# A change to a kernel

A Trainium2 kernel in raw Bass. Each change is traced through the code before it is run; then its result is given, and at the end why.

## The inputs

From the reference program:

~~~python
D_MODEL = 1024
BATCH = 1
SEQ = 512
DEPTH = 2
N_MIXERS = 2
N_A_LAYERS = (DEPTH + 1) // 2
N_B_LAYERS = DEPTH // 2
CONV_KERNEL = 31
POOL_WINDOWS = (2, 4, 8, 16)
N_POOL_GROUPS = len(POOL_WINDOWS)
POOL_GROUP_DIM = D_MODEL // N_POOL_GROUPS
D_FF = ((8 * D_MODEL // 3 + 127) // 128) * 128
FFN_CONV_KERNEL = 3
RMS_EPS = 1e-6
LN_EPS = 1e-5
kernel_name = "hybrid_conformerconv_msnpool_convffn"
_drawn_inputs = setup_inputs
def setup_inputs(seed: int = 0) -> dict:
    key = jax.random.key(seed)
    ks = jax.random.split(key, 24)
    f32 = jnp.float32
    D, G, Cg = D_MODEL, N_POOL_GROUPS, POOL_GROUP_DIM
    nrm = lambda k, shape, sc: jax.random.normal(k, shape, f32) * sc
    gain = lambda k, shape: 1.0 + 0.05 * jax.random.normal(k, shape, f32)
    return {
        "x": jax.random.normal(ks[0], (BATCH, SEQ, D), f32),
        "norm_mix": gain(ks[1], (DEPTH, D)),
        "norm_ffn": gain(ks[2], (DEPTH, D)),
        "conv_w_pw1": nrm(ks[3], (N_A_LAYERS, D, 2 * D), D ** -0.5),
        "conv_b_pw1": nrm(ks[4], (N_A_LAYERS, 2 * D), 0.02),
        "conv_w_dw": nrm(ks[5], (N_A_LAYERS, CONV_KERNEL, D), CONV_KERNEL ** -0.5),
        "conv_b_dw": nrm(ks[6], (N_A_LAYERS, D), 0.02),
        "conv_ln_g": gain(ks[7], (N_A_LAYERS, D)),
        "conv_ln_b": nrm(ks[8], (N_A_LAYERS, D), 0.02),
        "conv_w_pw2": nrm(ks[9], (N_A_LAYERS, D, D), D ** -0.5),
        "conv_b_pw2": nrm(ks[10], (N_A_LAYERS, D), 0.02),
        "pool_w": nrm(ks[11], (N_B_LAYERS, G, Cg, Cg), Cg ** -0.5),
        "pool_b": nrm(ks[12], (N_B_LAYERS, D), 0.02),
        "pool_scale": gain(ks[13], (N_B_LAYERS, D)),
        "ffn_w_up": nrm(ks[14], (DEPTH, D, 2 * D_FF), D ** -0.5),
        "ffn_w_dw": nrm(ks[15], (DEPTH, FFN_CONV_KERNEL, D_FF), FFN_CONV_KERNEL ** -0.5),
        "ffn_b_dw": nrm(ks[16], (DEPTH, D_FF), 0.02),
        "ffn_w_down": nrm(ks[17], (DEPTH, D_FF, D), D_FF ** -0.5),
        "final_norm": gain(ks[18], (D,)),
    }
def setup_inputs(seed=0):
    import zlib
    import numpy as np
    out = dict(_drawn_inputs(seed))
    spreads = {}
    factors = {'conv_b_pw1': 4.253,
     'conv_ln_b': 5.035,
     'conv_b_pw2': 3.193,
     'pool_b': 4.289,
     'ffn_b_dw': 4.644}
    for name, (base, spread) in spreads.items():
        noise = np.random.default_rng([zlib.crc32(name.encode()), seed]).standard_normal(out[name].shape)
        drawn = base * np.exp(spread * noise) if base else spread * noise
        out[name] = __import__('jax').numpy.asarray(drawn.astype(out[name].dtype))
    for name, factor in factors.items():
        out[name] = (out[name] * factor).astype(out[name].dtype)
    return out
~~~

## The kernel

This version passes the check below. Parts that the changes do not touch are left out, as marked.

~~~python
import concourse.bass as bass
from concourse import mybir
from contextlib import ExitStack
P = 128
D = 1024
T = 512
FF = 2816
KD = D // P
KF = FF // P
UNIT = 8 * 2 * P
PART = UNIT // 4
PARTS = 4
# ... lines 13 to 17 left out
WINDOWS = (2, 4, 8, 16)
GROUP = D // len(WINDOWS)
BLOCKS = T // P
HT = T // 2
BAND = 3 * P
START = 16
BAND_COLS = len(WINDOWS) * (BAND + START)
# ... lines 25 to 27 left out
PW1_STEPS = 4
PW2_STEPS = 2
UP_STEPS = KF // 2
DOWN_STEPS = KD
PLAIN = 3
FAST = UP_STEPS - PLAIN
UNIT_HALF = UNIT // 2
KH = KD // 2
EARLY = 2 * PLAIN
LATE = KF - EARLY
LATE_GROUPS = {6: 4, 10: 8, 14: 12, 18: 14, 20: 16}
ORDER = (1, 5, 6, 3, 7, 2, 4)
PRODUCTS = len(ORDER)
PLACE = {product: n for n, product in enumerate(ORDER)}
RING = 4
TURNS = ((1, None), (5, None), (None, 0), (6, None), (None, 1), (3, None), (None, 2), (7, None), (None, 3),
         (2, None), (None, 4), (4, None), (None, 5), (None, 6), (None, 7))
MIXED = {5: 0, 6: 1, 7: 2, 4: 3}
# ... lines 46 to 52 left out
DRAINED_PW1, DRAINED_UP = 0, (PW1_STEPS, PW1_STEPS + PLAIN)
# ... lines 54 to 93 left out
def build(nc, x_in, vecs, ident_in, band_in, w_pw1, w_pw2, w_up, w_down, w_pool, out):
    f32, f32r = mybir.dt.float32, mybir.dt.float32r
    ALU, ACT = mybir.AluOpType, mybir.ActivationFunctionType
    MUL, ADD, SUB = ALU.mult, ALU.add, ALU.subtract
    ctx = ExitStack()
    with ctx:
        at = [nc.sbuf_base]
        def place(name, shape, dt, offset=None):
            size = 4
            for n in shape[1:]:
                size *= n
            size = (size + 31) // 32 * 32
            if offset is None:
                offset = at[0]
                at[0] += size
            return nc.alloc_sbuf_tensor_at(name, shape, dt, offset=offset)
# ... lines 110 to 123 left out
        U_HI = at[0]
        u_hi = place("u_hi", [P, EARLY, T], f32r)
        U_LO = at[0]
        u_lo = place("u_lo", [P, KF, T], f32r)
        u_sum = place("u_sum", [P, KF, T], f32, U_LO)
        SIDE_AT = at[0]
        late_hi = place("late_hi", [P, LATE, T], f32r)
        H_HI = at[0]
# ... lines 132 to 135 left out
        w_raw = [place(f"w_raw{s}", [P, UNIT], f32) for s in range(2)]
        RING_AT = at[0]
        w_hi, w_lo = [None, None], [None, None]
        for s in range(2):
            w_hi[s] = place(f"w_hi{s}", [P, UNIT], f32r)
            w_lo[s] = place(f"w_lo{s}", [P, UNIT], f32r)
        ring_hi = [place(f"ring_hi{n}", [P, KH, P], f32r, RING_AT + 4096 * n) for n in range(RING)]
        ring_lo = [place(f"ring_lo{n}", [P, KH, P], f32r, RING_AT + 4096 * n + 2048) for n in range(RING)]
        ring_sum = [place(f"ring_sum{n}", [P, KH, P], f32, RING_AT + 4096 * n + 2048) for n in range(RING)]
        rms = place("rms", [P, T], f32)
        sumsq = place("sumsq", [P, T], f32)
        sq = place("sq", [P, 2, T], f32)
        ACT_IN = at[0]
        act_in = place("act_in", [P, 2, 2 + T], f32)
# ... lines 150 to 157 stand in the diff
        as_is_whole = [place(f"as_is_whole{n}", [P, 2, 2, KH, HT], f32, SIDE_AT + 32768 + 16384 * n) for n in range(2)]
        first_two, fifth = sq[:, 0, :], sumsq[:, 0:HT]
        conv_out = place("conv_out", [P, KD, T], f32, U_HI)
        o = U_HI + KD * T * 4
        glu = place("glu", [P, 4, PAD + T + 2], f32, o)
# ... lines 163 to 169 left out
        assert at_stage + QUADS * (TP + LAG) * 4 <= U_HI + 2 * KF * T * 4
        stages = [place(f"stage{n}", [P, QUADS, TP + LAG], f32, spot) for n, spot in enumerate((at_stage, U_HI + KD * T * 4 + 13056))]
        stage = [stages[0], stages[0], stages[1], stages[0]]
        spots = (U_HI + 6 * T * 4, H_HI, H_HI + 4096, H_HI + 8192)
# ... lines 174 to 184 left out
        near_mean = near_r[:, :].bitcast(f32)
        minus = place("minus", [P, PHASES, P], f32r)
        side_sum, side_product = [conv_out[:, 4 + t, :] for t in range(2)], [conv_out[:, 3, :], sq[:, 1, :]]
        var_tok = place("var_tok", [P, BLOCKS], f32, Y_AT + 2048)
        delta_tok = place("delta_tok", [P, BLOCKS], f32, Y_AT + 2080)
# ... lines 190 to 202 stand in the diff
        def sems(name, n=2):
            return [sem(f"{name}{i}") for i in range(n)]
        par_loaded, ident_loaded, out_stored = sem("par_loaded"), sem("ident_loaded"), sem("out_stored")
        taps_loaded = sem("taps_loaded")
        x_loaded = sems("x_loaded", 5)
# ... lines 208 to 211 left out
        drained = sems("drained", 4)
# ... lines 213 to 235 left out
        u_rounded, u_split = sems("u_rounded"), sems("u_split")
# ... lines 237 to 241 left out
        corner_added, edge_added, gate_used = sem("corner_added"), sem("edge_added"), sems("gate_used")
        late_rounded, late_split = sem("late_rounded"), sem("late_split")
        h_scaled, mixed_added, mixed_rounded, mixed_split = sem("h_scaled"), sem("mixed_added"), sem("mixed_rounded"), sem("mixed_split")
        as_is_rounded, as_is_split = sem("as_is_rounded"), sem("as_is_split")
# ... lines 246 to 258 left out
        def as_f32(ap):
            return ap.bitcast(f32)
# ... lines 261 to 270 left out
        def step_of(layer, i):
            return FAST * layer + i - PLAIN
# ... lines 273 to 288 left out
        def _(sp):
            def load_x(n, first, last):
                sp.dma_start(x_res[:, first:last, :], x_in[:, first:last, :]).then_inc(x_loaded[n], 16)
# ... lines 292 to 304 left out
            def load_step(source, first, m, columns):
                for s in range(2):
                    sp.wait_ge(w_split[s], m)
                    sp.dma_start(w_raw[s][:, 0:columns], source[first + s]).then_inc(raw_loaded[s], 16)
# ... lines 309 to 321 left out
            for layer in range(DEPTH):
                if layer == 1:
                    for t in range(2):
                        sp.wait_ge(gate_used[t], FAST)
# ... lines 326 to 329 left out
                for i in range(PLAIN, UP_STEPS):
# ... lines 331 to 340 left out
                    for u in range(2):
# ... lines 342 to 345 left out
                        sp.dma_start(w_raw[u][:, UNIT_HALF:UNIT], w_up[source + u][:, UNIT_HALF:UNIT]).then_inc(far_loaded[u], 16)
# ... lines 347 to 352 left out
                    load_step(w_down, 2 * e + 2 * DOWN_STEPS * layer, M_DOWN[layer] + e, DOWN_UNIT)
            for h in range(2):
                for c in range(0, KD, 1 + h):
                    sp.wait_ge(out_ready, KD // 2 * h + c // 2 + 1)
                    sp.dma_start(out[:, c, h * HT:(h + 1) * HT], out_sb[:, c, h * HT:(h + 1) * HT]).then_inc(out_stored, 16)
# ... lines 358 to 367 stand in the diff
            nc.gpsimd.memset(ones[:, :], 1.0).then_inc(consts_set, 1)
            nc.gpsimd.memset(mean_w[:, :], NEAR_SCALE / D).then_inc(consts_set, 1)
            nc.gpsimd.memset(eps[:, 0:1], RMS_EPS).then_inc(consts_set, 1)
            nc.gpsimd.memset(eps[:, 1:2], LN_EPS).then_inc(consts_set, 1)
            nc.gpsimd.memset(act_in[:, :, 0:2], 0.0).then_inc(consts_set, 1)
# ... lines 373 to 382 left out
            for t in range(max(WINDOWS) - 1):
                nc.gpsimd.memset(inv_count[:, t:t + 1], 1.0 / (t + 1)).then_inc(consts_set, 1)
            def split(s, m):
                pool.wait_ge(w_rounded[s], m + 1)
                nc.gpsimd.tensor_tensor(w_lo[s][:, :], w_raw[s][:, :], as_f32(w_hi[s][:, :]), SUB).then_inc(w_split[s], 1)
            def split_even(n):
                pool.wait_ge(even_rounded, n + 1)
                nc.gpsimd.tensor_tensor(even_lo[:, n, :, :], by_phase(glu_even[:, n % 2, :]), as_f32(even_hi[:, n, :, :]), SUB).then_inc(even_split, 1)
            def build_lo(n):
                nc.gpsimd.tensor_tensor(block_lo[:, n * ENTRIES:(n + 1) * ENTRIES, :], quad_mask[:, :].unsqueeze(1).broadcast_to([P, ENTRIES, QUAD]),
                                        as_f32(tap_lo[:, n, :]).unsqueeze(2).broadcast_to([P, ENTRIES, QUAD]), MUL).then_inc(lo_built, 1)
# ... lines 394 to 400 left out
            nc.gpsimd.tensor_tensor(tap_lo[:, :, :], tap_pad[:, :, :, :].rearrange("p n i h -> p n (i h)"), as_f32(tap_hi[:, :, :]), SUB).then_inc(taps_split, 1)
# ... lines 402 to 431 left out
            for t in range(2):
                pool.wait_ge(side_added, 2 * (SIDE_TAPS - 2) + t + 1)
                nc.gpsimd.tensor_tensor(side_sum[t], side_sum[t], near_mean, SUB).then_inc(side_centred, 1)
            for c in range(3):
                nc.gpsimd.tensor_tensor(conv_out[:, c, :], conv_out[:, c, :], near_mean, SUB).then_inc(dev_early, 1)
# ... lines 437 to 447 left out
            add_square(3)
            add_parts(2)
            pool.wait_ge(conv_added, 3)
            nc.gpsimd.tensor_tensor(dev_sq[:, 6, :], conv_out[:, 6, :], conv_out[:, 6, :], MUL).then_inc(sixth_squared, 1)
# ... lines 452 to 459 stand in the diff
            nc.gpsimd.tensor_tensor(up_lo[:, :], w_raw[0][:, :], as_f32(up_hi[:, :]), SUB).then_inc(w_split[0], 1)
            plain = band[:, 0:len(WINDOWS) * BAND].rearrange("p (g c) -> p g c", g=len(WINDOWS))
# ... lines 462 to 469 stand in the diff
        @block.scalar
        def _(act):
            def round_unit(s, m, columns):
                act.wait_ge(raw_loaded[s], 16 * (m + 1))
                act.wait_ge(unit_done[s], m)
                nc.scalar.activation(w_hi[s][:, 0:columns], w_raw[s][:, 0:columns], ACT.Copy).then_inc(w_rounded[s], 1)
            def round_x(c, norm, s_index, t, hi=h_hi):
                act.wait_ge(summed, s_index)
                nc.scalar.activation(sq[:, t, :], chunk(x_res, c), ACT.Square).then_inc(squared, 1)
                if norm is not None:
                    nc.scalar.activation(chunk(hi, c), chunk(x_res, c), ACT.Copy, scale=col(norm, c)).then_inc(h_rounded, 1)
            def root(n):
                act.wait_ge(stat_mm, n + 1)
                nc.scalar.activation(rms[:, :], bank[BANK_SUM][:, :], ACT.Sqrt, scale=1.0 / D, bias=eps[:, 0:1]).then_inc(root_done, 1)
            act.wait_ge(consts_set, CONSTS)
            nc.scalar.activation(warm[:, :], eps[:, 0:1], ACT.Copy)
# ... lines 486 to 488 left out
            def round_in(c):
                act.wait_ge(x_loaded[(0, 1, 2, 2, 3, 3, 4, 4)[c]], 16)
                nc.scalar.activation(h_hi[:, c, :], x_res[:, c, :], ACT.Copy, scale=col("mix0", c)).then_inc(h_rounded, 1)
            def round_part(n):
                act.wait_ge(part_loaded[n] if n < PARTS - 1 else raw_loaded[0], 16)
                at_part = slice(n * PART, (n + 1) * PART)
                nc.scalar.activation(w_hi[0][:, at_part], w_raw[0][:, at_part], ACT.Copy).then_inc(part_rounded if n < PARTS - 1 else w_rounded[0], 1)
# ... lines 496 to 504 left out
            nc.scalar.activation(w_hi[1][:, :], w_raw[1][:, :], ACT.Copy).then_inc(w_rounded[1], 1)
# ... lines 506 to 511 left out
            def root_by_token(n, offset):
                nc.scalar.activation(root_tok[:, :], bank[BANK_SUM][:, 0:BLOCKS], ACT.Sqrt, scale=1.0 / D, bias=eps[:, offset:offset + 1]).then_inc(tok_root, 1)
            def read_spread(n, dst):
                act.wait_ge(spread_mm, n + 1)
                nc.scalar.activation(dst[:, :], bank[BANK_SUM][:, :], ACT.Copy).then_inc(spread_read, 1)
            def tap_columns():
                act.wait_ge(taps_loaded, 16)
                for n, c in enumerate(CONV_TILES):
                    for h in range(PARTS_OF_TAPS):
                        at, n_taps = COL["w_dw"] + c * TAPS + h * HALF_TAPS, min(HALF_TAPS, TAPS - h * HALF_TAPS)
                        nc.scalar.activation(tap_pad[:, n, 1:1 + n_taps, h], par[:, at:at + n_taps], ACT.Copy).then_inc(taps_copied, 1)
                act.wait_ge(ident_loaded, 16)
                for q in range(QUADS):
                    nc.scalar.activation(quad_mask[quad(q), :], ident[quad(q), quad(q)], ACT.Copy).then_inc(mask_set, 1)
                act.wait_ge(taps_copied, PARTS_OF_TAPS * len(CONV_TILES))
                act.wait_ge(mask_set, QUADS)
                nc.scalar.activation(tap_hi[:, :, :], tap_pad[:, :, :, :].rearrange("p n i h -> p n (i h)"), ACT.Copy).then_inc(taps_rounded, 1)
# ... lines 529 to 533 left out
            def set_bias(q):
                source = par[quad(q), COL["b_dw"]:COL["b_dw"] + KD].rearrange("p (a b) -> p a b", a=2)[:, :, 2:4]
                for p in range(PHASES):
                    nc.scalar.activation(bias_out[quad(PARTS_OF_TAPS * p), q, :].rearrange("p (a b) -> p a b", a=2), source, ACT.Copy).then_inc(bias_set, 1)
            def sigmoid(i):
                for t in range(2):
                    act.wait_ge(drained[2 + t], DRAINED_PW1 + i + 1)
                    nc.scalar.activation(gate[:, t, :], gate[:, t, :], ACT.Sigmoid, bias=col("b_pw1", KD + 2 * i + t)).then_inc(gate_ready[t], 1)
            def round_even(n):
                act.wait_ge(glu_done[n % 2], CONV_TILES[n] // 2 + 1)
                nc.scalar.activation(even_hi[:, n, :, :], by_phase(glu_even[:, n % 2, :]), ACT.Copy).then_inc(even_rounded, 1)
# ... lines 545 to 575 left out
            for k in range(SIDE_TAPS):
                for t in range(2):
# ... lines 578 to 582 left out
                    nc.scalar.activation(side_product[t] if k else side_sum[t], glu[:, 2 + t, at_tap:at_tap + T], ACT.Copy, scale=col("w_dw", (4 + t) * TAPS + at_tap)).then_inc(side_ready, 1)
# ... lines 584 to 587 left out
            nc.scalar.activation(near_r[:, :], bank[BANK_MEAN][:, :], ACT.Copy).then_inc(near_copied, 1)
# ... lines 589 to 608 left out
            nc.scalar.activation(delta_tok[:, :], bank[BANK_DEV][:, 0:T:P], ACT.Copy, scale=1.0 / D).then_inc(delta_copied, 1)
            nc.scalar.activation(var_tok[:, :], bank[BANK_DEV][:, 0:T:P], ACT.Square, scale=D ** -0.5).then_inc(mean_squared, 1)
            act.wait_ge(var_step, 2)
            nc.scalar.activation(bank[BANK_DEV_SQ][:, 0:T:P], bank[BANK_DEV_SQ][:, 0:T:P], ACT.Sqrt, scale=1.0 / D, bias=eps[:, 1:2]).then_inc(tok_root, 1)
            nc.scalar.activation(warm[:, :], eps[:, 0:1], ACT.Silu)
            def swish(c, tokens, n):
# ... lines 615 to 617 left out
                nc.scalar.activation(v_hi[:, c, tokens], conv_out[:, c, tokens], ACT.Copy).then_inc(v_rounded, 1)
            for half in range(2):
                swish(0, slice(half * HT, (half + 1) * HT), half + 1)
            for c in range(1, KD):
                swish(c, slice(0, T), c + 2)
            def pw2_step(j, next_m):
                for s in range(2):
                    for t in range(2):
                        c = 4 * j + 2 * s + t
                        act.wait_ge(x_updated, X_PW2 + c + 1)
                        round_x(c, "ffn0", S_PW2 + c, t, f_hi)
                    round_unit(s, next_m, UNIT)
# ... lines 630 to 636 left out
                nc.scalar.activation(y[:, t, :], y[:, t, :], ACT.Silu).then_inc(silu_done[t], 1)
            def plain_step(layer, i):
                m, f = M_UP[layer], DRAINED_UP[layer]
                if 0 < i < PLAIN - 1:
                    round_unit(0, m + i + 1, UNIT)
                for t in range(2):
                    act.wait_ge(drained[t], f + i + 1)
                    conv_middle(layer, i, t)
# ... lines 645 to 670 stand in the diff
                slot_free(act, layer, i, n)
                if product in (1, 2, 4):
                    act.wait_ge((near_loaded if product == 1 else far_loaded)[0], 16 * step)
                    source = raw_block(0 if product == 1 else 1, 1 if product == 4 else 0)
                else:
                    act.wait_ge({5: sum1, 6: sum2, 7: sum3, 3: sum4}[product], step)
                    source = ring_sum[slot][:, :, :]
                nc.scalar.activation(ring_hi[slot][:, :, :], source, ACT.Copy).then_inc(op_rounded, 1)
            def round_gate(layer, i, half):
                step, at_half = step_of(layer, i), slice(half * UNIT_HALF, (half + 1) * UNIT_HALF)
                act.wait_ge((far_loaded if half else near_loaded)[1], 16 * (step + 1))
                if i == PLAIN:
                    act.wait_ge(unit_done[1], M_UP[layer] + PLAIN)
                else:
                    act.wait_ge(gate_done, 2 * step - 1 + half)
                nc.scalar.activation(w_hi[1][:, at_half], w_raw[1][:, at_half], ACT.Copy).then_inc(gate_rounded, 1)
            def copy_first(layer, i):
                act.wait_ge(product_done, job(layer, i, PLACE[1]) + 1)
                if step_of(layer, i):
                    act.wait_ge(edge_added, step_of(layer, i))
                nc.scalar.activation(first_two[:, 0:HT], bank[BANK_LOW][:, 0:HT], ACT.Copy).then_inc(first_copied, 1)
            def copy_fifth(layer, i):
                act.wait_ge(product_done, job(layer, i, PLACE[5]) + 1)
                if step_of(layer, i):
                    act.wait_ge(corner_added, step_of(layer, i))
                nc.scalar.activation(fifth, bank[BANK_EDGE][:, HT:T], ACT.Copy).then_inc(fifth_copied, 1)
            def copy_second(layer, i):
                act.wait_ge(product_done, job(layer, i, PLACE[6]) + 1)
                nc.scalar.activation(first_two[:, HT:T], bank[BANK_LOW][:, 0:HT], ACT.Copy).then_inc(second_copied, 1)
            def copy_low(layer, i):
                act.wait_ge(product_done, job(layer, i, PLACE[4]) + 1)
                act.wait_ge(conv3_done[1], UP_STEPS * layer + i)
                nc.scalar.activation(act_in[:, 1, 2:2 + HT], bank[BANK_LOW][:, 0:HT], ACT.Copy).then_inc(low_copied, 1)
            def round_late(layer, c):
                act.wait_ge(product_done, job(layer, UP_STEPS - 1, PLACE[(5, 6, 7, 4)[c // 4]]) + 1)
                act.wait_ge(gate_used[c % 2], step_of(layer, (EARLY + c) // 2) + 1)
                nc.scalar.activation(late_hi[:, c, :], u_sum[:, EARLY + c, :], ACT.Copy).then_inc(late_rounded, 1)
            def fast_step(layer, i):
                last, after = i == UP_STEPS - 1, step_of(layer, i) + 1
                if i > PLAIN:
                    silu(layer, i - 1, 1)
                    round_gate(layer, i, 1)
                copy_first(layer, i)
                copy_fifth(layer, i)
                round_op(layer, i, PLACE[7])
                round_op(layer, i, PLACE[2])
                copy_second(layer, i)
                round_op(layer, i, PLACE[4])
# ... lines 719 to 721 left out
                else:
                    round_op(layer, i + 1, PLACE[1])
                    round_op(layer, i + 1, PLACE[5])
                    round_gate(layer, i + 1, 0)
                    round_op(layer, i + 1, PLACE[6])
# ... lines 727 to 749 left out
            def round_band():
                act.wait_ge(band_loaded, 16)
                nc.scalar.activation(band[:, :], band_raw[:, :], ACT.Copy).then_inc(band_rounded, 1)
            def down_step(layer, j, columns):
                m = M_DOWN[layer]
                for t in range(2):
# ... lines 756 to 761 left out
                    if layer == 1:
                        nc.scalar.activation(chunk(x_res, 2 * j + t), chunk(x_res, 2 * j + t), ACT.Copy, scale=col("final", 2 * j + t)).then_inc(final_scaled, 1)
            for layer in range(DEPTH):
                if layer == 1:
                    act.wait_ge(raw_loaded[0], 16 * (M_UP[1] + 1))
                    act.wait_ge(unit_done[1], M_POOL)
                    nc.scalar.activation(up_hi[:, :], w_raw[0][:, :], ACT.Copy).then_inc(w_rounded[0], 1)
                    act.wait_ge(stat_mm, 3)
                    nc.scalar.activation(root_tok[:, :], bank[BANK_SUM][:, 0:BLOCKS], ACT.Sqrt, scale=1.0 / D, bias=eps[:, 0:1]).then_inc(root_done, 1)
                    act.wait_ge(rms_ready, 3)
                    act.wait_ge(band_rounded, 1)
                    for group in range(len(WINDOWS)):
                        if group == 3:
                            plain = band[:, 0:len(WINDOWS) * BAND].rearrange("p (g c) -> p g c", g=len(WINDOWS))
                            nc.scalar.activation(band_first[:, :, START:2 * P], as_f32(plain[:, :, P + START:3 * P]), ACT.Copy).then_inc(first_rounded, 1)
                        for j in range(BLOCKS):
                            act.wait_ge(map_mm, BLOCKS * group + j // 2 * 2 + 2)
                            nc.scalar.activation(map_hi[:, j, group * GROUP:(group + 1) * GROUP], map_bank(group, j), ACT.Copy, scale=root_tok[:, j:j + 1]).then_inc(map_rounded, 1)
                    for c in range(KD):
                        act.wait_ge(x_updated, X_POOL + c + 1)
                        nc.scalar.activation(f_hi[:, c, :], x_res[:, c, :], ACT.Copy, scale=col("ffn1", c)).then_inc(h_rounded, 1)
                        nc.scalar.activation(pool_sq[:, c, :], x_res[:, c, :], ACT.Square).then_inc(squared, 1)
# ... lines 784 to 802 left out
                else:
# ... lines 804 to 808 left out
                    nc.scalar.activation(x_res[:, 2 * j, :], x_res[:, 2 * j, :], ACT.Copy, scale=col("final", 2 * j)).then_inc(final_scaled, 1)
# ... lines 810 to 820 left out
        def _(dve):
            V = nc.vector
            def split_unit(s, m, columns):
                dve.wait_ge(w_rounded[s], m + 1)
                V.tensor_tensor(w_lo[s][:, 0:columns], w_raw[s][:, 0:columns], as_f32(w_hi[s][:, 0:columns]), SUB).then_inc(w_split[s], 1)
# ... lines 826 to 883 left out
            def taps(n, first=0, last=TAPS):
                for k in range(first, last):
                    for t in range(2):
                        c, acc = 2 * SUM_PAIRS[n] + t, bank[BANKS_ACC[t]][:, :]
                        src, w = glu[:, 2 * n + t, k:k + T], col("w_dw", c * TAPS + k)
                        if k:
                            dve.wait_ge(tap_step[t], TAPS * n + k + (n == 1 and k >= CENTRED_AT))
                            V.scalar_tensor_tensor(acc if k < TAPS - 1 - n * SIDE_TAPS else conv_out[:, c, :], src, w, acc, MUL, ADD).then_inc(tap_step[t], 1)
                        else:
# ... lines 893 to 895 left out
                            V.tensor_scalar(acc, src, w, col("b_dw", c), MUL, ADD).then_inc(tap_step[t], 1)
# ... lines 897 to 902 left out
            def drain_gate(i):
                for t in range(2):
                    dve.wait_ge(unit_done[0], M_PW1 + i + 1)
                    V.tensor_tensor(gate[:, t, :], bank[BANKS_PW1[i][0] + t][:, :], rms[:, :], MUL).then_inc(drained[2 + t], 1)
            def scale_val(i):
                for t in range(2):
                    val = bank[BANKS_PW1[i][1] + t][:, :]
                    dve.wait_ge(unit_done[1], M_PW1 + i + 1)
                    V.tensor_tensor(val, val, rms[:, :], MUL).then_inc(drained[t], 1)
            def multiply(i):
                for t in range(2):
                    dve.wait_ge(gate_ready[t], i + 1)
                    dve.wait_ge(drained[t], DRAINED_PW1 + i + 1)
# ... lines 916 to 919 left out
                    V.scalar_tensor_tensor(dst, bank[BANKS_PW1[i][1] + t][:, :], col("b_pw1", 2 * i + t), gate[:, t, :], ADD, MUL).then_inc(glu_done[t], 1)
# ... lines 921 to 950 left out
            V.scalar_tensor_tensor(var_bank, var_tok[:, :], -1.0, var_bank, MUL, ADD).then_inc(var_step, 1)
# ... lines 952 to 955 left out
            def centre(c):
                V.tensor_tensor(conv_out[:, c, :], conv_out[:, c, :], bank[BANK_DELTA][:, :], SUB).then_inc(centred, 1)
# ... lines 958 to 963 left out
            V.tensor_tensor(conv_out[:, 0, 0:HT], conv_out[:, 0, 0:HT], bank[BANK_HALF][:, 0:HT], MUL).then_inc(normed, 1)
            centre(1)
            dve.wait_ge(spread_mm, 1)
            V.tensor_tensor(conv_out[:, 0, HT:T], conv_out[:, 0, HT:T], bank[BANK_SUM][:, HT:T], MUL).then_inc(normed, 1)
            for c in range(1, KD):
                dve.wait_ge(centred, c + 1)
                V.tensor_tensor(conv_out[:, c, :], conv_out[:, c, :], bank[BANK_SUM][:, :], MUL).then_inc(normed, 1)
# ... lines 971 to 973 left out
            for j in range(PW2_STEPS):
                for s in range(2):
# ... lines 976 to 979 left out
                    for t in range(2):
                        c = 4 * j + 2 * s + t
                        split_x(c, "ffn0", H_PW2 + c, Q_PW2 + c, S_PW2 + c, t, f_hi, f_lo)
                    split_unit(s, M_PW2 + j + 1, UNIT)
            def conv_rest(layer, i, t):
                w, done = COL["ffn_dw"] + 4 * (layer * KF + 2 * i + t), UP_STEPS * layer + i + 1
                dve.wait_ge(tap2_done[t], done)
                V.scalar_tensor_tensor(y[:, t, :], act_in[:, t, 1:1 + T], par[:, w + 1:w + 2], y[:, t, :], MUL, ADD).then_inc(tap1_done[t], 1)
                dve.wait_ge(tap1_done[t], done)
                V.scalar_tensor_tensor(y[:, t, :], act_in[:, t, 0:T], par[:, w:w + 1], y[:, t, :], MUL, ADD).then_inc(conv3_done[t], 1)
            def plain_step(layer, i):
                m = M_UP[layer]
                for t in range(2):
                    dve.wait_ge(unit_done[0], m + i + 1)
# ... lines 994 to 1038 stand in the diff
                n = MIXED[product]
                dve.wait_ge(mixed_rounded, 4 * layer + n + 1)
                dve.wait_ge(mixed_added, 4 * (layer + 1))
                V.tensor_tensor(mixed[n][:, 1, :, :], mixed_whole[n][:, :, :], as_f32(mixed[n][:, 0, :, :]), SUB).then_inc(mixed_split, 1)
            def add_weights(layer, i, product):
                n, step = PLACE[product], step_of(layer, i)
                slot_free(dve, layer, i, n)
                dst, one, two = [ring_sum[job(layer, i, m) % RING][:, :, :] for m in (n, PLACE[5], PLACE[6])]
                if product == 5:
                    dve.wait_ge(near_loaded[0], 16 * (step + 1))
                    dve.wait_ge(far_loaded[0], 16 * (step + 1))
                    V.tensor_tensor(dst, raw_block(0, 1), raw_block(1, 1), ADD).then_inc(sum1, 1)
                if product == 6:
                    dve.wait_ge(sum1, step + 1)
                    V.tensor_tensor(dst, one, raw_block(0, 0), SUB).then_inc(sum2, 1)
                if product == 3:
                    dve.wait_ge(sum2, step + 1)
                    V.tensor_tensor(dst, raw_block(1, 0), two, SUB).then_inc(sum4, 1)
                if product == 7:
                    V.tensor_tensor(dst, raw_block(0, 0), raw_block(0, 1), SUB).then_inc(sum3, 1)
            def split_op(layer, i, product):
                n = PLACE[product]
                slot, step = job(layer, i, n) % RING, step_of(layer, i)
                dve.wait_ge(op_rounded, job(layer, i, n) + 1)
                if product == 5:
                    dve.wait_ge(sum2, step + 1)
                if product == 6:
                    dve.wait_ge(sum4, step + 1)
                source = {1: raw_block(0, 0), 2: raw_block(1, 0), 4: raw_block(1, 1)}.get(product, ring_sum[slot][:, :, :])
                V.tensor_tensor(ring_lo[slot][:, :, :], source, as_f32(ring_hi[slot][:, :, :]), SUB).then_inc(op_split, 1)
            def split_gate(layer, i, half):
# ... lines 1070 to 1083 stand in the diff
                V.tensor_tensor(u_sum[:, 2 * i + t, :], gate_bank(i, t)[:, :], y[:, t, :], MUL).then_inc(gate_used[t], 1)
            def fast_step(layer, i):
                last, after = i == UP_STEPS - 1, step_of(layer, i) + 1
                if i > PLAIN:
                    use_gate(layer, i - 1, 0)
                    split_gate(layer, i, 1)
                    use_gate(layer, i - 1, 1)
                add_weights(layer, i, 7)
                split_op(layer, i, 7)
                split_op(layer, i, 2)
                split_op(layer, i, 4)
                dve.wait_ge(product_done, job(layer, i, PLACE[7]) + 1)
                dve.wait_ge(fifth_copied, after)
                if not last:
                    split_op(layer, i + 1, 1)
                V.tensor_tensor(act_in[:, 1, 2 + HT:2 + T], bank[BANK_LOW][:, 0:HT], fifth, ADD).then_inc(corner_added, 1)
                if not last:
                    add_weights(layer, i + 1, 5)
# ... lines 1102 to 1104 left out
                if not last:
                    add_weights(layer, i + 1, 6)
# ... lines 1107 to 1137 left out
            for layer in range(DEPTH):
                if layer == 1:
# ... lines 1140 to 1143 left out
                    def split_maps(group):
                        for j in range(BLOCKS):
                            dve.wait_ge(map_rounded, BLOCKS * group + j // 2 * 2 + 2)
                            at_group = slice(group * GROUP, (group + 1) * GROUP)
                            V.scalar_tensor_tensor(map_lo[:, j, at_group], map_bank(group, j), root_tok[:, j:j + 1], as_f32(map_hi[:, j, at_group]), MUL, SUB).then_inc(map_split, 1)
                    def split_updated(c):
                        dve.wait_ge(h_rounded, H_POOL + c + 1)
                        V.scalar_tensor_tensor(f_lo[:, c, :], x_res[:, c, :], col("ffn1", c), as_f32(f_hi[:, c, :]), MUL, SUB).then_inc(h_split, 1)
                    def update(c):
# ... lines 1153 to 1157 left out
                        V.scalar_tensor_tensor(start_sum[:, 0:w - 1], src[:, 0:w - 1], float(w), inv_count[:, 0:w - 1], MUL, MUL).then_inc(start_scaled, 1)
                        dve.wait_ge(start_scaled, c + 1)
                        V.scalar_tensor_tensor(x_res[:, c, 0:w - 1], start_sum[:, 0:w - 1], gain, x_res[:, c, 0:w - 1], MUL, ADD).then_inc(start_added, 1)
                        dve.wait_ge(start_added, c + 1)
                        V.scalar_tensor_tensor(x_res[:, c, w - 1:T], src[:, w - 1:T], gain, x_res[:, c, w - 1:T], MUL, ADD).then_inc(x_updated, 1)
# ... lines 1163 to 1175 left out
                    for c in range(KD):
                        dve.wait_ge(squared, Q_POOL + c + 1)
                        dve.wait_ge(summed, S_POOL + c + 1)
                        V.tensor_tensor(sumsq[:, :], sumsq[:, :], pool_sq[:, c, :], ADD).then_inc(summed, 1)
# ... lines 1180 to 1208 left out
        def _(pe):
            M = nc.tensor
# ... lines 1211 to 1416 left out
            def plain_step(layer, i):
                h = h_chunks(H_PW2, 6) if layer == 0 else h_chunks(H_POOL, 2)
                for s in range(2):
                    wait_drained((2 * s, 2 * s + 1), DRAINED_UP[layer] + i)
# ... lines 1421 to 1424 left out
            def product(layer, i, which):
                step, n = step_of(layer, i), PLACE[which]
                slot = job(layer, i, n) % RING
                if i == PLAIN:
                    if which in MIXED:
                        pe.wait_ge(mixed_split, 4 * layer + MIXED[which] + 1)
                    else:
                        pe.wait_ge(as_is_split, 2 * layer + (1 if which == 1 else 2))
# ... lines 1433 to 1445 left out
                half = slice(HT, T) if which in (5, 3) else slice(0, HT)
# ... lines 1447 to 1458 left out
            def gate_chunk(layer, i, k):
                step = step_of(layer, i)
                if k == 0:
                    if i == PLAIN:
                        pe.wait_ge(as_is_split, 2 * (layer + 1))
                    if i == PLAIN + 1:
                        wait_drained((2, 3), DRAINED_UP[layer] + PLAIN)
                    if step > 1:
                        for t in range(2):
                            pe.wait_ge(gate_used[t], step - 1)
                if k % KH == 0:
                    pe.wait_ge(gate_split, 2 * step + k // KH + 1)
# ... lines 1471 to 1492 left out
            def last_half(h):
# ... lines 1494 to 1496 left out
                for s in range(2):
                    pe.wait_ge(w_split[s], M_DOWN[1] + KD)
                    for k in range(DOWN_K):
                        kk = s * DOWN_K + k
                        last = three_passes(dst, s, k * P, u_high(kk)[:, at_half], u_lo[:, kk, at_half], kk == 0, kk == KF - 1)
# ... lines 1502 to 1509 left out
            def down_step(layer, j, tiles=2):
                for t in range(tiles):
                    e = 2 * j + t
                    pe.wait_ge(drained[t], DRAINED_UP[layer] + PLAIN)
                    pe.wait_ge(x_updated, X_DOWN[layer] + e - 1)
                    for s in range(2):
                        pe.wait_ge(w_split[s], M_DOWN[layer] + e + 1)
                        for b in range(2):
                            pe.wait_ge(u_split[b], PLAIN * (layer + 1))
                        for k in range(DOWN_K):
                            kk = s * DOWN_K + k
                            if kk in LATE_GROUPS:
                                pe.wait_ge(late_split, LATE * layer + LATE_GROUPS[kk])
                            last = three_passes(bank[t][:, :], s, k * P, u_high(kk), u_lo[:, kk, :], kk == 0, kk == KF - 1)
                        last.then_inc(unit_done[s], 1)
            for layer in range(DEPTH):
                if layer == 1:
                    for group in range(len(WINDOWS)):
# ... lines 1528 to 1532 left out
                        if group == 3:
                            pe.wait_ge(map_split, BLOCKS)
                        for j in range(BLOCKS):
                            for k in range(2):
# ... lines 1537 to 1539 left out
                                first = M.matmul(map_bank(group, j), tok_hi, hi, start=k == 0, stop=False)
                                if group == 2 and j == 0 and k == 0:
                                    first.then_inc(unit_done[0], 1)
# ... lines 1543 to 1550 left out
                    for c in range(KD):
                        group, dst = c // 2, bank[BANKS_WINDOW[c]]
                        pe.wait_ge(map_split, BLOCKS * (group + 1))
# ... lines 1554 to 1582 left out
            for t in range(2):
                pe.wait_ge(gate_used[t], 2 * FAST)
# ... lines 1585 to 1629 left out
~~~

## The check

Each version is built for the chip and then run in the instruction-level simulator with its race detector on. The run must end, and the outputs must be finite and agree with the reference within bounds. A version can fail by a data race, a semaphore race, a deadlock, NaN or inf, wrong values, a read of memory that it has not written, or a refusal by the build. The simulator fills memory that was never written with NaN and refuses most reads of bytes that still belong to an earlier tile. The race detector takes semaphore waits and drains, with what follows from them, as order. Queue order serves between TensorE's matmuls and transposes, except in the row-tile case below; on another engine it does not order a compute instruction's write after an earlier compute instruction's read, whatever the distance. It also counts as data races, when nothing orders them, two engines on one PSUM bank and 32-partition quadrant, reads included; two matmuls from different row tiles of one tiling mode into one bank and quadrant; and two Pool instructions in which different Q7 cores both read or both write the same 16 partitions, the cores being counted from each operand's start partition. A wait on an engine's compute instruction covers its earlier compute instructions. Most reads of SBUF or PSUM bytes last written under another tensor's name are refused, padding included.

## Change 1, to the kernel above

~~~diff
--- before.py
+++ after.py
@@ -150,8 +150,9 @@
         Y_AT = at[0]
         y = place("y", [P, 2, T], f32)
         v_hi, v_lo = h_hi, h_lo
-        f_hi = place("f_hi", [P, KD, T], f32r, U_HI + 24576)
-        f_lo = place("f_lo", [P, KD, T], f32r, U_HI + 40960)
+        F_AT = U_HI + (2 * EARLY - 2) * T * 4
+        f_hi = place("f_hi", [P, KD, T], f32r, F_AT)
+        f_lo = place("f_lo", [P, KD, T], f32r, F_AT + KD * T * 4)
         mixed = [place(f"mixed{n}", [P, 2, KH, HT], f32r, SIDE_AT + 8192 * n) for n in range(4)]
         mixed_whole = [place(f"mixed_whole{n}", [P, KH, HT], f32, SIDE_AT + 8192 * n + 4096) for n in range(4)]
         as_is = [place(f"as_is{n}", [P, 2, 2, KH, HT], f32r, SIDE_AT + 32768 + 16384 * n) for n in range(2)]
@@ -190,13 +191,14 @@
         in_sq = place("in_sq", [P, KD, T], f32, U_HI)
         band_raw = place("band_raw", [P, BAND_COLS], f32, ACT_IN)
         band = place("band", [P, BAND_COLS], f32r, ACT_IN)
-        map_hi = place("map_hi", [P, BLOCKS, D], f32r, U_HI + 57344)
-        map_lo = place("map_lo", [P, BLOCKS, D], f32r, U_HI + 57344 + BLOCKS * D * 4)
-        pool_sq = place("pool_sq", [P, KD, T], f32, H_HI)
+        MAP_AT = F_AT + 2 * KD * T * 4
+        map_hi = place("map_hi", [P, BLOCKS, D], f32r, MAP_AT)
+        map_lo = place("map_lo", [P, BLOCKS, D], f32r, MAP_AT + BLOCKS * D * 4)
+        pool_sq = place("pool_sq", [P, KD, T], f32, max(H_HI, MAP_AT + 2 * BLOCKS * D * 4))
         out_sb = place("out_sb", [P, KD, T], f32, H_HI)
-        up_hi = place("up_hi", [P, UNIT], f32r, U_HI + 4096)
-        up_lo = place("up_lo", [P, UNIT], f32r, U_HI + 4096 + UNIT * 4)
-        band_first = place("band_first", [P, len(WINDOWS), 2 * P], f32r, U_HI + 20480)
+        up_hi = place("up_hi", [P, UNIT], f32r, U_HI)
+        up_lo = place("up_lo", [P, UNIT], f32r, U_HI + UNIT * 4)
+        band_first = place("band_first", [P, len(WINDOWS), 2 * P], f32r, U_HI + 16384)
         bank = [ctx.enter_context(nc.psum_tensor(f"bank{b}", [P, T], f32)) for b in range(8)]
         def sem(name):
             return ctx.enter_context(nc.semaphore(name))
@@ -358,10 +360,6 @@
             sp.wait_ge(out_stored, 16 * 2 * KD)
         @block.gpsimd
         def _(pool):
-            def split_as_is(layer, n):
-                pool.wait_ge(as_is_rounded, 2 * layer + n + 1)
-                pool.wait_ge(mixed_added, 4 * (layer + 1))
-                nc.gpsimd.tensor_tensor(as_is[n][:, :, 1, :, :], as_is_whole[n][:, :, 1, :, :], as_f32(as_is[n][:, :, 0, :, :]), SUB).then_inc(as_is_split, 1)
             def split_late(layer, c):
                 pool.wait_ge(late_rounded, LATE * layer + c + 1)
                 nc.gpsimd.tensor_tensor(u_lo[:, EARLY + c, :], u_sum[:, EARLY + c, :], as_f32(late_hi[:, c, :]), SUB).then_inc(late_split, 1)
@@ -452,8 +450,6 @@
             for c in range(KD):
                 pool.wait_ge(v_rounded, c + 2)
                 nc.gpsimd.tensor_tensor(v_lo[:, c, :], conv_out[:, c, :], as_f32(v_hi[:, c, :]), SUB).then_inc(v_split, 1)
-            for n in range(2):
-                split_as_is(0, n)
             for c in range(LATE):
                 split_late(0, c)
             pool.wait_ge(w_rounded[0], M_UP[1] + 1)
@@ -462,8 +458,6 @@
             starts = band[:, len(WINDOWS) * BAND:BAND_COLS].rearrange("p (g c) -> p g c", g=len(WINDOWS))
             pool.wait_ge(band_rounded, 1)
             nc.gpsimd.tensor_tensor(band_first[:, :, 0:START], as_f32(plain[:, :, P:P + START]), as_f32(starts), ADD).then_inc(first_rounded, 1)
-            for n in range(2):
-                split_as_is(1, n)
             for c in range(LATE):
                 split_late(1, c)
         CONSTS = 10 + 2 * PHASES + max(WINDOWS) - 1
@@ -645,26 +639,31 @@
                 for t in range(2):
                     silu(layer, i, t)
                 if i == 1:
-                    for product in (5, 6, 7, 4):
-                        round_mixed(layer, product)
-                    for n in range(2):
-                        round_as_is(layer, n)
+                    round_as_is(layer, 1)
+                    round_mixed(layer, 5)
+                    round_mixed(layer, 6)
                 if i == PLAIN - 1:
                     for n in range(4):
                         round_op(layer, PLAIN, n)
                     round_gate(layer, PLAIN, 0)
-                    round_gate(layer, PLAIN, 1)
+                else:
+                    round_unit(1, m + i + 1, UNIT)
                 for t in range(2):
                     act.wait_ge(drained[2 + t], f + i + 1)
                     nc.scalar.activation(u_hi[:, 2 * i + t, :], y[:, t, :], ACT.Copy).then_inc(u_rounded[t], 1)
-                if i < PLAIN - 1:
-                    round_unit(1, m + i + 1, UNIT)
+                if i == 0:
+                    round_as_is(layer, 0)
+                if i == 1:
+                    round_mixed(layer, 7)
+                    round_mixed(layer, 4)
+                if i == PLAIN - 1:
+                    round_gate(layer, PLAIN, 1)
             def round_mixed(layer, product):
                 n = MIXED[product]
                 act.wait_ge(mixed_added, 4 * layer + n + 1)
                 nc.scalar.activation(mixed[n][:, 0, :, :], mixed_whole[n][:, :, :], ACT.Copy).then_inc(mixed_rounded, 1)
             def round_as_is(layer, n):
-                act.wait_ge(h_scaled, KD * (layer + 1))
+                act.wait_ge(h_scaled, KD * layer + KH * (n + 1))
                 nc.scalar.activation(as_is[n][:, :, 0, :, :], as_is_whole[n][:, :, 1, :, :], ACT.Copy).then_inc(as_is_rounded, 1)
             def round_op(layer, i, n):
                 product, slot, step = ORDER[n], job(layer, i, n) % RING, step_of(layer, i) + 1
@@ -994,45 +993,67 @@
                     V.tensor_tensor(act_in[:, t, 2:2 + T], bank[t][:, :], rms[:, :], MUL).then_inc(drained[t], 1)
                 if 0 < i < PLAIN - 1:
                     split_unit(0, m + i + 1, UNIT)
+                if i == PLAIN - 1:
+                    split_op(layer, PLAIN, 1)
+                    add_weights(layer, PLAIN, 5)
                 for t in range(2):
                     conv_rest(layer, i, t)
-                if i == 0:
-                    scale_h(layer)
-                if i == 1:
-                    for product in (5, 6, 7, 4):
-                        add_mixed(layer, product)
-                if i == PLAIN - 1:
-                    build_ahead(layer)
+                before_gate(layer, i)
                 for t in range(2):
                     dve.wait_ge(silu_done[t], UP_STEPS * layer + i + 1)
                     V.tensor_tensor(y[:, t, :], y[:, t, :], rms[:, :], MUL).then_inc(act_scaled[t], 1)
-                if i == 1:
-                    for product in (5, 6):
-                        split_mixed(layer, product)
-                if i == PLAIN - 1:
-                    for half in range(2):
-                        split_gate(layer, PLAIN, half)
                 for t in range(2):
                     dve.wait_ge(act_scaled[t], PLAIN * layer + i + 1)
                     dve.wait_ge(unit_done[1], m + i + 1)
                     V.tensor_tensor(y[:, t, :], bank[2 + t][:, :], y[:, t, :], MUL).then_inc(drained[2 + t], 1)
+                if i < PLAIN - 1:
+                    split_unit(1, m + i + 1, UNIT)
+                else:
+                    split_gate(layer, PLAIN, 0)
                 for t in range(2):
                     dve.wait_ge(u_rounded[t], PLAIN * layer + i + 1)
                     V.tensor_tensor(u_lo[:, 2 * i + t, :], y[:, t, :], as_f32(u_hi[:, 2 * i + t, :]), SUB).then_inc(u_split[t], 1)
-                if i < PLAIN - 1:
-                    split_unit(1, m + i + 1, UNIT)
+                behind_gate(layer, i)
+            def before_gate(layer, i):
+                if i == 0:
+                    scale_h(layer, 0, 2)
                 if i == 1:
-                    for product in (7, 4):
-                        split_mixed(layer, product)
-            def scale_h(layer):
+                    add_mixed(layer, 5)
+                    add_mixed(layer, 6)
+                if i == PLAIN - 1:
+                    add_weights(layer, PLAIN, 6)
+                    split_op(layer, PLAIN, 5)
+                    split_mixed(layer, 5)
+            def behind_gate(layer, i):
+                if i == 0:
+                    scale_h(layer, 2, KD)
+                if i == 1:
+                    add_mixed(layer, 7)
+                    add_mixed(layer, 4)
+                    split_as_is(layer, 0)
+                    split_as_is(layer, 1)
+                if i == PLAIN - 1:
+                    split_op(layer, PLAIN, 6)
+                    split_mixed(layer, 6)
+                    add_weights(layer, PLAIN, 3)
+                    split_op(layer, PLAIN, 3)
+                    split_gate(layer, PLAIN, 1)
+                    split_mixed(layer, 7)
+                    split_mixed(layer, 4)
+            def scale_h(layer, first, last):
                 norm = "ffn0" if layer == 0 else "ffn1"
-                for c in range(KD):
+                for c in range(first, last):
                     V.scalar_tensor_tensor(as_is_whole[c // KH][:, :, 1, c % KH, :], x_res[:, c, :].rearrange("p (h t) -> p h t", h=2), col(norm, c), rms[:, :].rearrange("p (h t) -> p h t", h=2), MUL, MUL).then_inc(h_scaled, 1)
+            def split_as_is(layer, n):
+                dve.wait_ge(as_is_rounded, 2 * layer + n + 1)
+                dve.wait_ge(mixed_added, 4 * (layer + 1))
+                V.tensor_tensor(as_is[n][:, :, 1, :, :], as_is_whole[n][:, :, 1, :, :], as_f32(as_is[n][:, :, 0, :, :]), SUB).then_inc(as_is_split, 1)
             def add_mixed(layer, product):
                 near, far = [[whole[:, half, 1, :, :] for half in range(2)] for whole in as_is_whole]
                 whole = [part[:, :, :] for part in mixed_whole]
                 dve.wait_ge(h_scaled, KD * (layer + 1))
-                dve.wait_ge(mixed_added, 4 * layer + MIXED[product]) if layer or MIXED[product] else None
+                if layer or MIXED[product]:
+                    dve.wait_ge(mixed_added, 4 * layer + MIXED[product])
                 a, b = {5: (near[1], near[0]), 6: (far[1], whole[0]), 7: (far[1], near[1]), 4: (far[0], whole[1])}[product]
                 V.tensor_tensor(whole[MIXED[product]], a, b, SUB).then_inc(mixed_added, 1)
             def split_mixed(layer, product):
@@ -1070,14 +1091,6 @@
                 at_half = slice(half * UNIT_HALF, (half + 1) * UNIT_HALF)
                 dve.wait_ge(gate_rounded, 2 * step_of(layer, i) + half + 1)
                 V.tensor_tensor(w_lo[1][:, at_half], w_raw[1][:, at_half], as_f32(w_hi[1][:, at_half]), SUB).then_inc(gate_split, 1)
-            def build_ahead(layer):
-                split_op(layer, PLAIN, 1)
-                add_weights(layer, PLAIN, 5)
-                add_weights(layer, PLAIN, 6)
-                split_op(layer, PLAIN, 5)
-                add_weights(layer, PLAIN, 3)
-                split_op(layer, PLAIN, 6)
-                split_op(layer, PLAIN, 3)
             def use_gate(layer, i, t):
                 dve.wait_ge(silu_done[t], UP_STEPS * layer + i + 1)
                 dve.wait_ge(gate_done, 2 * (step_of(layer, i) + 1))
~~~

### Trace

1. The diff in order, without judgement.
 - Hunk 1: `F_AT` replaces the offsets of `f_hi` and `f_lo`.
 - Hunk 2: `MAP_AT` moves `map_hi` and `map_lo`; `pool_sq` gets a `max`; `up_hi`, `up_lo` and `band_first` drop by 4096 bytes.
 - Hunks 3 to 5: Pool loses `split_as_is` and its four calls (semaphores `as_is_rounded`, `mixed_added`, `as_is_split`).
 - Hunk 6: ACT `plain_step` reorders `round_as_is`, `round_mixed`, `round_unit(1, ...)` and `round_gate`; `round_as_is` waits for a smaller `h_scaled`.
 - Hunk 7: DVE `plain_step` gains `before_gate` and `behind_gate`, takes over `split_as_is`, splits `scale_h` in two, and puts `split_op(layer, PLAIN, 1)` and `add_weights(layer, PLAIN, 5)` ahead of `conv_rest`.
 - Hunk 8: `build_ahead` is removed.

2. Layout in bytes from `U_HI`. `u_hi` is 0 to 12288, `u_lo` 12288 to 57344, `late_hi` 57344 to 90112, and `H_HI` is 90112. `F_AT` is 10*2048 = 20480, so `f_hi` is 20480 to 36864 and `f_lo` is 36864 to 53248. The maps run 53248 to 86016, below `H_HI`, so `pool_sq` stays at `H_HI`. `up_hi` is 0 to 8192, `up_lo` 8192 to 16384, and `band_first` 16384 to 20480. These new ranges do not overlap each other.

3. Does `f_hi` collide with `u_lo` chunks 4 and 5 (20480 to 24576)? Those chunks are written at i = 2, after `dve.wait_ge(unit_done[1], m + i + 1)` for the same step. That wait covers PE's last plain step, and later steps take `as_is` and `mixed`. No overlap in time is left.

4. Does `up_hi` collide with `u_hi` chunks 0 and 1 in layer 1? ACT writes them after `drained[2 + t]` reaches f + 1. DVE gives that increment only after `unit_done[1]` reaches m + 1, by which point the earlier PE reads of `up_hi` for step 0 are covered. `band_first` now lies over `u_lo` chunks 2 and 3, written at i = 1, long after the pooling matmuls. `map_hi` starts over `u_lo` chunks 20 and 21 of layer 0. ACT waits for `map_mm`, and those matmuls come behind the down projection on PE. In layer 0, `f_hi` now covers 4096 more bytes of `glu` (which starts at 16384). It is written only after `x_updated` from pw2, which depends on the finished convolution.

5. First trip, i = 0, layer 0.
 - ACT: `conv_middle`, `silu`, then `round_unit(1, m + 1)` behind `unit_done[1]` >= m + 1, then `u_hi`, then `round_as_is(layer, 0)` with `h_scaled` >= 4.
 - DVE: `conv_rest`, `scale_h(0, 2)`, the gate products, `split_unit(1, m + 1)`, `u_lo`, `scale_h(2, 8)`.
 - Chunks 0 to 3 are exactly `as_is_whole[0]`, so 4 is the right count. ACT's unit rounding needs PE and SP's load of a slot already split, and PE needs units already split. The trip ends.

6. Middle trip, i = 1.
 - ACT does `round_as_is(layer, 1)` at `h_scaled` >= 8, already given by the tail of i = 0. It then does `round_mixed` 5 and 6 at `mixed_added` 1 and 2, which DVE gives in `before_gate` ahead of its gate products.
 - ACT then rounds unit 1 and writes `u_hi`. DVE's `u_lo` waits for that, then DVE does `add_mixed` 7 and 4, which feed ACT's last two `round_mixed`.
 - `split_as_is` waits for `as_is_rounded` 1 and 2, both issued by ACT with no need of those splits, and for `mixed_added` 4 before it overwrites the wholes that `add_mixed` read. All three operands are SBUF fp32 or f32r tensors on VectorE, and the total on `as_is_split` stays 2 per layer. Nothing hangs here.

7. Last trip, i = 2 = PLAIN - 1. DVE now issues, in this order: the two `drained[t]` multiplies, `split_op(layer, PLAIN, 1)`, `add_weights(layer, PLAIN, 5)`, then `conv_rest(layer, i, t)`. Inside `split_op` stands `dve.wait_ge(op_rounded, job(layer, i, n) + 1)` with n = `PLACE[1]` = 0. This is the first ring operand. Who supplies that increment, and when?

8. `op_rounded` is incremented in `round_op`: `nc.scalar.activation(ring_hi[slot][:, :, :], source, ACT.Copy).then_inc(op_rounded, 1)`. For i = PLAIN, ACT calls it from `plain_step` under `if i == PLAIN - 1: for n in range(4): round_op(layer, PLAIN, n)`. That block stands after `for t in range(2): silu(layer, i, t)`. So ACT must pass both `silu` calls of i = 2 before the first `round_op`. The Trainium skill's PSUM page says the ScalarE and VectorE queues are strict FIFO, so neither engine can jump its own blocked instruction.

9. What does `silu` need? The head of its definition is among the lines left out; its activation is `nc.scalar.activation(y[:, t, :], y[:, t, :], ACT.Silu)`, in place on `y`. The last writer of `y` before it is DVE's `conv_rest`, whose final tap does `.then_inc(conv3_done[t], 1)`. The passing program needs a cross-engine wait there, since `y[:, t, :]` is both read and rewritten. The value that fits is `conv3_done[t]` >= UP_STEPS*layer + i + 1, i.e. 3. Without such a wait, ACT would race with DVE on every plain step, which the passing version cannot do.

10. The circle in layer 0: DVE sits in `split_op` at `op_rounded` >= 1 (count 0). ACT sits in `silu(0, 2, 0)` at `conv3_done[0]` >= 3 (count 2). The third increment belongs to `conv_rest(0, 2, 0)`, behind DVE's blocked wait. Could the count be met earlier? The only visible increment of `op_rounded` is in `round_op`. `round_op` for step PLAIN is called nowhere before this block, and fast steps come later. Formerly `build_ahead` ran after `conv_rest`, which broke the circle; that order is gone.

11. Could PE, Pool or SP free it? None of them increments `op_rounded` or `conv3_done` in the printed lines. PE can finish plain step 2 and then waits for `op_split` or `as_is_split` work. Pool waits at `late_rounded` in `split_late(0, 0)`. All engines stop.

12. Remaining places. `split_op(layer, PLAIN, 5)` in `before_gate` waits for `sum2` 1, which `add_weights(..., 6)` gives just ahead of it, and for ACT's second `round_op`. `split_gate(layer, PLAIN, 0)` matches a `round_gate` placed before `u_hi`, and the second half comes after `u_hi` on both engines. These orders would fit, but they are never reached.

13. Weighing. Layout and the moved `as_is` work hold in steps 2 to 6. The wait placed ahead of `conv_rest` closes a DVE and ACT cycle at i = 2 of layer 0, on every schedule. The only unseen link is the wait at the head of `silu`, which the in-place `y` update requires. The forecast is a hang.

Verdict before the run: it deadlocks (chance of passing: 3 in 100).

### Result

The version deadlocked.

~~~text
DeadlockException: Deadlock detected!
simulate(): machine quiescent with 44 timeline(s) still parked — deadlock:
  core 0 I-1024: parked on SemWait { wait: SyncWait { sync_type: semaphore, id: 191, ant_name: Some("conv3_done0"), wait_mode: sem_ge_imm, wait_value: Some(3), wait_reg: None }, receive_overhead_ns: 8 }
  core 0 I-244: parked on SemWait { wait: SyncWait { sync_type: semaphore, id: 207, ant_name: Some("sum3"), wait_mode: sem_ge_imm, wait_value: Some(1), wait_reg: None }, receive_overhead_ns: 0 }
  core 0 I-2812: parked on SemWait { wait: SyncWait { sync_type: semaphore, id: 209, ant_name: Some("op_rounded"), wait_mode: sem_ge_imm, wait_value: Some(1), wait_reg: None }, receive_overhead_ns: 7 }
  core 0 I-605: parked on SemWait { wait: SyncWait { sync_type: semaphore, id: 223, ant_name: Some("late_rounded"), wait_mode: sem_ge_imm, wait_value: Some(1), wait_reg: None }, receive_overhead_ns: 35 }
  core 0 I-6092: parked on SemWait { wait: SyncWait { sync_type: semaphore, id: 210, ant_name: Some("op_split"), wait_mode: sem_ge_imm, wait_value: Some(1), wait_reg: None }, receive_overhead_ns: 29 }
[cut]
~~~

## Trying a fix

Step 10 found it: `op_rounded` >= 1 parks the Vector engine, and `conv3_done0` >= 3 parks ScalarE; its first `round_op` must precede `silu`. Step 12 missed two further closed waits on `sum4`: `split_op(layer, PLAIN, 6)` precedes `add_weights(layer, PLAIN, 3)`, and fourth `round_op` precedes `round_gate`. The message is cut.

~~~diff
--- before.py
+++ after.py
@@ -637,4 +637,6 @@
                     act.wait_ge(drained[t], f + i + 1)
                     conv_middle(layer, i, t)
+                if i == PLAIN - 1:
+                    round_op(layer, PLAIN, 0)
                 for t in range(2):
                     silu(layer, i, t)
@@ -644,5 +646,5 @@
                     round_mixed(layer, 6)
                 if i == PLAIN - 1:
-                    for n in range(4):
+                    for n in range(1, 3):
                         round_op(layer, PLAIN, n)
                     round_gate(layer, PLAIN, 0)
@@ -658,4 +660,5 @@
                     round_mixed(layer, 4)
                 if i == PLAIN - 1:
+                    round_op(layer, PLAIN, 3)
                     round_gate(layer, PLAIN, 1)
             def round_mixed(layer, product):
@@ -1034,7 +1037,7 @@
                     split_as_is(layer, 1)
                 if i == PLAIN - 1:
+                    add_weights(layer, PLAIN, 3)
                     split_op(layer, PLAIN, 6)
                     split_mixed(layer, 6)
-                    add_weights(layer, PLAIN, 3)
                     split_op(layer, PLAIN, 3)
                     split_gate(layer, PLAIN, 1)
~~~

Product 1 is rounded before `silu`, products 5 and 6 after it, and product 3 behind `u_hi`, where `add_weights(layer, PLAIN, 3)` now supplies `sum4` ahead of `split_op` 6. Counts and operand order on `op_rounded` and `op_split` stay. The risk lies in the unprinted `slot_free`, which likely needs only TensorE's last plain unit, and in a race from the moved buffers or splits that the hang hid. A pass is the likelier end. Chance of passing: 83 in 100.

The patched version passed the check.

The run confirms that the patched order ends without deadlock or race in the simulator; it was not run on a chip. The patch cures the fault and keeps the layout. It gives up ScalarE's early rounding of product 3, which now stands behind `u_hi`; by the printed waits, `add_weights(layer, PLAIN, 3)` in `before_gate` would let that rounding stay ahead of `u_hi`. No hunk was tested alone. "must precede `silu`" is too strong: `split_op` behind `conv_rest` also opens that cycle. The reading of `slot_free` was a guess, since its definition is among the lines left out.

## Why change 1 failed

The deciding rule is that ScalarE and VectorE take their queues strictly in order, as the Trainium skill's PSUM page says. Before the change `build_ahead` stood behind `conv_rest`, and its add for product 3 stood ahead of the split for product 6 and of `split_gate`, which kept these waits open. The two waits on `sum4` follow from the code; no run showed them alone. A chip would hang too, since nothing can satisfy the semaphore waits.

The trace in hindsight. Steps 7 to 10 decided it and reached the real cause. Step 9 inferred the wait in the left-out head of `silu`, and the message confirmed it, as it did step 11's waits of Pool and TensorE.

Step 12 is false where it says "These orders would fit". For this step the increment of `sum4` stood in `behind_gate`, past `split_gate(layer, PLAIN, 0)` and past `split_op(layer, PLAIN, 6)`. The first needs a `round_gate` that ScalarE had put behind its wait for `sum4`; the second needs `sum4` itself, so VectorE would have waited on its own later instruction.

The sums of step 2 are right by the code. The first run stopped before the overlap of step 3 and before those of step 4 in layer 1 could come up. The patched version keeps that layout and passed, so in the simulator they hold.

To carry over. When work is reordered on an in-order engine, check each wait whose own place or whose increment has moved: nothing that the increment needs, directly or through other engines, may stand behind that wait, and on the same engine the increment itself must stand ahead of it. After finding one cycle, trace the remaining waits of this kind the same way, including every semaphore in a lookup such as `3: sum4`.
